# A change to a kernel

A Trainium2 kernel in raw Bass. Each change is traced through the code before it is run; then its result is given, and at the end why.

## The inputs

From the reference program:

~~~python
D_MODEL = 1024
BATCH = 1
SEQ = 1024
DEPTH = 2
DEC_BATCH = 1
DEC_SEQ = 64
PAST_LEN = 1024
CHUNK = 64
D_MIX = D_MODEL
A_WIDTH = D_MIX // 2
A_BLOCKS = 8
A_BLOCK_W = A_WIDTH // A_BLOCKS
CONV_W = 4
LRU_C = 8.0
B_HEAD_DIM = 64
B_WIDTH = D_MIX // 4
B_HEADS = B_WIDTH // B_HEAD_DIM
IDX_HEADS = 8
IDX_DIM = 32
TOPK_MAX = 256
C_HALF = 32
C_HEAD_DIM = 2 * C_HALF
C_WIDTH = D_MIX // 4
C_HEADS = C_WIDTH // C_HEAD_DIM
Q_BLOCK = 128
EPS = 1e-6
IN_SIZES = (A_WIDTH, A_WIDTH, B_WIDTH, B_WIDTH, B_WIDTH, B_WIDTH, IDX_HEADS * IDX_DIM, IDX_DIM, IDX_HEADS,
            C_WIDTH, C_WIDTH, C_WIDTH, C_WIDTH)
D_IN = sum(IN_SIZES)
kernel_name = 'hybrid_rglru_dsa_diffattn_stream_step'
~~~

The reference program's inputs, by name, type and shape:

~~~text
x_prompt: float32 [1, 1024, 1024]
x_sample: float32 [1, 64, 1024]
cache_a_conv: float32 [2, 1, 3, 512]
state_a_h: float32 [2, 1, 512]
cache_b_k: float32 [2, 1, 1024, 4, 64]
cache_b_v: float32 [2, 1, 1024, 4, 64]
cache_b_kidx: float32 [2, 1, 1024, 32]
cache_c_k: float32 [2, 1, 1024, 4, 64]
cache_c_v: float32 [2, 1, 1024, 4, 64]
norm_pre: float32 [2, 1024]
norm_post: float32 [2, 1024]
w_in: float32 [2, 1024, 3368]
w_out: float32 [2, 1024, 1024]
a_conv_w: float32 [2, 4, 512]
a_conv_b: float32 [2, 512]
a_rg_w: float32 [2, 8, 64, 64]
a_rg_b: float32 [2, 512]
a_in_w: float32 [2, 8, 64, 64]
a_in_b: float32 [2, 512]
a_lambda: float32 [2, 512]
c_lam_q1: float32 [2, 32]
c_lam_k1: float32 [2, 32]
c_lam_q2: float32 [2, 32]
c_lam_k2: float32 [2, 32]
c_subln: float32 [2, 64]
~~~

## The kernel

This version passes the check below. Parts that the changes do not touch are left out, as marked.

~~~python
import concourse.bass as bass
from concourse import mybir
from contextlib import ExitStack
DEPTH = 2
P = 128
DM = 1024
KT = DM // P
NPR, NSA = 1024, 64
N = NPR + NSA
NT = 9
SAMPLE = NT - 1
PAST = 1024
AW = 512
AJ = AW // P
# ... lines 15 to 26 left out
UW = 256
# ... lines 28 to 31 left out
RING = 2
# ... lines 33 to 35 left out
def rows(t):
    return P if t < SAMPLE else NSA
def width(t):
    return P * (t + 1) if t < SAMPLE else PAST + NSA
# ... lines 40 to 50 left out
SCORED = [t for t in range(NT) if width(t) > TOPK]
SC0, _at = {}, 0
for _t in SCORED:
    SC0[_t] = _at
    _at += width(_t)
SCW = _at
IXW = SCW // 2 + N
ORDER = [7, SAMPLE, 6, 0, 1, 2, 3, 4, 5]
BITS = 31
SPLITS = [6, 2, BITS - 8]
SHARED = 10
ACT_TILES = [6, 7, SAMPLE]
DVE_TILES = [t for t in SCORED if t not in ACT_TILES]
# ... lines 64 to 76 stand in the diff
ATT = [(t, kind, h) for t in ORDER for kind in "CB" for h in range(units_of(t, kind))]
NTH = [ORDER.index(t) for t, _, _ in ATT]
FIRST = [NTH.index(n) for n in range(NT)] + [len(ATT)]
FIRST_B = [FIRST[n] + 4 for n in range(NT)]
def maps_of(i):
    t, kind, _ = ATT[i]
    return 2 if kind == "C" and t != SAMPLE else 1
def last_map(n, kind):
    i = (FIRST_B[n] if kind == "C" else FIRST[n + 1]) - 1
    return ("qk", i, maps_of(i) - 1)
def proj_steps(t):
    return KT if t == SAMPLE else 2 * KT
# ... lines 89 to 92 left out
def schedule():
    units = ATT
    steps = []
    waiting = []
    finish = []
    hold = [FIRST[ORDER.index(SAMPLE) + 1] + FIRST_PROJ]
    begun = [0]
    def scores(i):
# ... lines 101 to 103 left out
        return [[("qk", i, m)] + ([("qk2", i, m)] if units[i][0] == SAMPLE else []) + [("exp", i, m)]
                for m in range(maps_of(i))]
    def take(i, most):
        new = []
        while waiting and most and i >= hold[0]:
            n, q = waiting.pop(0)
            new.append(("proj", n, q))
            most -= 1
            if q == proj_steps(ORDER[n]) - 1:
                new.append(("square", n))
                late = 2 if mix_place(n + 1) == mix_place(n) else 1
                finish.append((i + 1, n))
                if late == 2:
                    hold[0] = i + 2
        return new
    steps += sum(scores(0), []) + LAST_ROWS
    for i, (t, kind, h) in enumerate(units):
        nk = -(-width(t) // P)
        groups = [("tr", i, g) for g in range(-(-nk // 4))]
        rows_now = [("rows", finish.pop(0)[1])] if finish and finish[0][0] <= i else []
        quota = QUOTA.get(t, 0)
        pv = [("pv", i - 1)] if i else []
        div = [("div", i - 1)] if i else []
        n = NTH[i]
        ytr = []
        if i - FIRST[n] == YTR + 1 and n:
            ytr = [("ytr", n - 1)]
            waiting += [(n - 1, q) for q in range(proj_steps(ORDER[n - 1]))]
        nxt = scores(i + 1)
        one, two = (nxt + [[], []])[:2]
        own = [("comb", i)]
# ... lines 135 to 165 stand in the diff
    steps += new + [("rows", NT - 1)]
    return steps
def front():
    def mm(u, s, p):
        return [("mm", u, s, p, k) for k in range(KT)]
    steps = [("xt", 0), ("xt", 1), ("xt", 2)] + mm("iq", 0, 0) + [("xt", 3)] + mm("iq", 1, 0)
    steps += [("xt", 4), ("xt", 5)] + mm("iq", 0, 1) + [("xt", 6), ("xt", 7), ("xt", 8)] + mm("iq", 1, 1)
    steps += mm("iq", 0, 2) + mm("iq", 1, 2)
    for p in range(2):
        steps += mm("ik", 0, p)
# ... lines 176 to 184 left out
    steps += todo[:KT]
    todo = todo[KT:]
    steps += [("iw",), ("iqs", SCORED[0], 0), ("iqs", SCORED[0], 1)]
    credit = 0.0
    for t in SCORED:
        w = min(width(t), PAST)
        for h in range(HI):
            steps.append(("ix", t, h))
            credit += 0.25 + w / 960 - w / 2400
            if h in (3, 5) and t != SCORED[-1]:
                steps.append(("iqs", SCORED[SCORED.index(t) + 1], h // 4))
            while credit > 0.64 and todo:
                steps.append(todo.pop(0))
                credit -= 0.64
    steps.append(("ixr",))
    todo += [k for u in UNITS[6:10] for s in range(2) for p in range(3) for k in mm(u, s, p)]
    done = 0
    for k in todo:
        steps.append(k)
        if k[4] < KT - 1:
            continue
        done += 1
        steps += after_piece(done)
    for n, (u, g) in enumerate([(u, g) for u in UNITS[10:] for g in range(len(TMG))]):
        if ("tm", u, g) in LAST_ROWS:
            continue
        steps.append(("tm", u, g))
        steps += [("count", b) for b, at in enumerate(COUNTS_AT) if at == n]
    return steps
# ... lines 214 to 218 left out
PAD_C_AT = [FIRST_B[n] if ORDER[n] != SAMPLE else FIRST[n] + 1 for n in range(NT - 1)] + [None]
MAPS = [s for s in STEPS if s[0] == "qk"]
# ... lines 221 to 223 left out
XJOB = {k: n for n, k in enumerate([s for s in FRONT if s[0] in ("xt", "iw", "iqs", "ix", "ixr")])}
# ... lines 225 to 227 left out
TJOB = {k: n for n, k in enumerate([s for s in STEPS if s[0] in ("tr", "ytr")])}
COMBINED = [0 if maps_of(i) == 1 else sum(maps_of(k) == 2 for k in range(i + 1)) for i in range(len(ATT))]
def groups_of(i):
    return -(-(-(-width(ATT[i][0]) // P)) // 4)
def build(nc, x0, w_in, acst, gate_w, npost, w_out, ckT, kidxT, vcache,
# ... lines 233 to 238 left out
    with ctx:
# ... lines 240 to 251 left out
        r_xn, at_xn = region("r_xn", KT * N)
        r_qk, at_qk = region("r_qk", 8 * N)
        r_vg, at_vg = region("r_vg", NT * DM)
        r_ax, at_ax = region("r_ax", AJ * AXW)
        r_ag, at_ag = region("r_ag", AJ * N)
        r_ix, at_ix = region("r_ix", IXW)
        r_sc, at_sc = region("r_sc", SCW + 64)
        r_w, at_w = region("r_w", RING * KT * UW + 320)
# ... lines 260 to 266 left out
        chunk = sb("chunk", P, bf16)
# ... lines 268 to 271 left out
        sm = sb("sm", 256)
        smi = sb("smi", 32, i32)
        xnT = r_xn[:, :].rearrange("p (k n) -> p k n", k=KT)
        kTc = r_xn[:, 0:4 * PAST].rearrange("p (c n) -> p c n", c=4)
        vc = r_xn[:, 4 * PAST:8 * PAST].rearrange("p (k n) -> p k n", k=8)
        wo = r_xn[:, 0:KT * DM].rearrange("p (k n) -> p k n", k=KT)
        qk = r_qk[:, :].rearrange("p (c n) -> p c n", c=8)
# ... lines 279 to 281 left out
        xt = [r_vg[:, t * DM:(t + 1) * DM] for t in range(NT)]
        xsq = r_qk[:, 4 * N:4 * N + DM]
        rl = [r_vg[:, b * N:(b + 1) * N] for b in range(2)]
        ac = [r_vg[:, j * ACW:(j + 1) * ACW] for j in range(AJ)]
        tw = [r_vg[:, (AJ + j) * ACW:(AJ + j + 1) * ACW] for j in range(AJ)]
        tall = r_vg[:, AJ * ACW:2 * AJ * ACW]
        ax = [r_ax[:, j * AXW:(j + 1) * AXW] for j in range(AJ)]
# ... lines 289 to 291 left out
        ag = r_ag[:, :].rearrange("p (j n) -> p j n", j=AJ)
# ... lines 293 to 305 left out
        qb = [rounded("qb_" + b, 4 * P, at)[:, :].rearrange("p (g c n) -> p g c n", g=2, c=2)
              for b, at in (("hi", at_xn + 4 * KT * DM), ("lo", at_w + 4 * 3904))]
# ... lines 308 to 315 left out
        unsel = {t: ixh[:, SC0[t]:SC0[t] + width(t)] for t in SCORED}
        eqs = ixh[:, SCW:SCW + N]
        eqn = r_ix[:, :].bitcast(u16)[:, SCW + N:SCW + 2 * N]
        sc = {t: r_sc[:, SC0[t]:SC0[t] + width(t)] for t in SCORED}
        ex = [r_sc[:, b * N:(b + 1) * N] for b in range(4)]
        ring = [r_w[:, b * KT * UW:(b + 1) * KT * UW].rearrange("p (k n) -> p k n", k=KT) for b in range(RING)]
# ... lines 322 to 326 left out
        wg = r_res[:, :].rearrange("p (j g n) -> p j g n", j=AJ, g=2)
        res = r_res
        res2, gpost2 = (a[:, :].rearrange("p (s b) -> p s b", s=2) for a in (r_res, gpost))
        ssx, rsx = sm[:, 0:NT], sm[:, 16:16 + NT]
        iw = sm[:, 32:32 + NT * HI].rearrange("p (t h) -> p t h", t=NT)
        cnt, need = sm[:, 104:111], sm[:, 112:119]
        sp4, nsp8 = sm[:, 124:128], sm[:, 220:224]
        spt = sm[:, 128:144].rearrange("p (a j) -> p a j", a=4)
        lams = sm[:, 144:148]
        nlam = sm[:, 148:149]
        negm = sm[:, 152:156]
        den = sm[:, 156:160]
        rden = sm[:, 160:164]
        mixc = sm[:, 164:166]
        msc, rsc = sm[:, 168:172], sm[:, 172:176]
        sso, rso, sso2 = sm[:, 176:178], sm[:, 178:180], sm[:, 180:181]
        hl = sm[:, 184:192].rearrange("p (j g) -> p j g", j=AJ)
        cvl = sm[:, 192:216].rearrange("p (j g c) -> p j g c", j=AJ, g=2)
        lamp = sm[:, 216:217]
        v, smask, cb, kb = smi[:, 0:7], smi[:, 7:14], smi[:, 14:21], smi[:, 21:28]
        bits = sb("bits", 32, i32)
        limit, kbf, maskf = sm[:, 224:231], sm[:, 231:238], sm[:, 238:241]
        sti, maski = sm[:, 241:256].bitcast(i32), smi[:, 28:31]
# ... lines 350 to 358 left out
        def sem(name):
            s = ctx.enter_context(nc.semaphore(name))
            SEMS.append(s)
            return s
# ... lines 363 to 371 left out
        x_in = [sem("x_in%d" % t) for t in range(NT)]
        cst_in, wg_zero, wg_in = sem("cst_in"), sem("wg_zero"), sem("wg_in")
        w_ready = [sem("w_ready0"), sem("w_ready1")]
# ... lines 375 to 393 left out
        hl_ready = sem("hl_ready")
        sel_ready = sem("sel_ready")
        cand_ready, act_counted = sem("cand_ready"), sem("act_counted")
        lam_s, lam_e, lam_ready = sem("lam_s"), sem("lam_e"), sem("lam_ready")
        negm_ready, comb_ready = sem("negm_ready"), sem("comb_ready")
        yh_ready, y_ready = sem("yh_ready"), sem("y_ready")
        yT_ready = sem("yT_ready")
        sso_ready, rso_ready, res_ready = sem("sso_ready"), sem("rso_ready"), sem("res_ready")
        xres_in, half_out = sem("xres_in"), sem("half_out")
        cst_next, w_next = sem("cst_next"), sem("w_next")
# ... lines 404 to 410 stand in the diff
        diag_made = ctx.enter_context(nc.semaphore("diag_made"))
# ... lines 412 to 425 stand in the diff
                    ins = nc.vector.memset(sm[:, 224 + b:225 + b], float(2 ** (BITS - 1 - b)))
                ins.then_inc(bits_made, 1)
                dve.wait_ge(bits_made, 1)
                nc.vector.tensor_copy(bits[:, 0:BITS], sm[:, 224:224 + BITS]).then_inc(bits_made, 1)
                dve.wait_ge(setup, 4)
                idr = r_xn[:, 0:P]
                nc.vector.tensor_copy(idr, ident[:, :]).then_inc(setup, 1)
                dve.wait_ge(setup, 5)
                fold = r_xn[:, P:P + DI]
                nc.vector.tensor_tensor(fold, idr[:, 0:DI], idr[:, DI:2 * DI], ALU.add).then_inc(setup, 1)
                dve.wait_ge(setup, 6)
                nc.vector.tensor_tensor(fold, fold, idr[:, 2 * DI:3 * DI], ALU.add).then_inc(setup, 1)
                dve.wait_ge(setup, 7)
                nc.vector.tensor_tensor(fold, fold, idr[:, 3 * DI:4 * DI], ALU.add).then_inc(setup, 1)
                dve.wait_ge(setup, 8)
                for n, m in enumerate((selh, sell)):
                    nc.vector.memset(m[:, :].bitcast(f32), 0.0).then_inc(setup, 1)
                    dve.wait_ge(setup, 9 + 3 * n)
                    for g in (n, n + 2):
                        nc.vector.tensor_copy(m[:, DI * g:DI * (g + 1)], fold).then_inc(setup, 1)
            @block.gpsimd
            def _(pool):
                nc.gpsimd.memset(ident[:, :], 0.0).then_inc(setup, 1)
                nc.gpsimd.memset(diagm[:, :], 0.0).then_inc(setup, 1)
                nc.gpsimd.memset(mhalf[:, :], -0.5)
                nc.gpsimd.memset(chunk[:, :], 0.0).then_inc(setup, 1)
                pool.wait_ge(setup, 3)
                nc.gpsimd.memset(chunk[0:64, 64:128], 1.0)
                nc.gpsimd.affine_select(out=ident[:, :], in_=ident[:, :], compare_op=ALU.not_equal, fill=1.0,
                                        base=0, pattern=[[-1, P]], channel_multiplier=1).then_inc(setup, 1)
                nc.gpsimd.affine_select(out=diagm[:, :], in_=diagm[:, :], compare_op=ALU.not_equal, fill=MASKED,
                                        base=0, pattern=[[-1, P]], channel_multiplier=1).then_inc(diag_made, 1)
                nc.gpsimd.memset(diag2[:, :], 0.0).then_inc(diag_made, 1)
                pool.wait_ge(diag_made, 2)
                for h in range(2):
                    nc.gpsimd.tensor_copy(diag2[0:NSA, NSA * h:NSA * (h + 1)], diagm[0:NSA, 0:NSA])
        def on_slot(key, w=3 * BANK, r=P):
            slot = slot_ap[SLOT[key] % 2][0:r, :]
            if ATT[key[1]][0] != SAMPLE and SLOT[key] % 2:
                slot = slot[:, BANK:] if width(ATT[key[1]][0]) > BANK else ps[0:r, BANK:2 * BANK]
            return slot[:, 0:min(w, slot.shape[1])]
        def wait_filled(eng, key):
            n = SLOT[key]
            eng.wait_ge(filled[n % 2], n // 2 + 1)
# ... lines 470 to 509 left out
        def evac_pT(eng, copy, i, g):
            r, w = P, width(ATT[i][0])
# ... lines 512 to 522 left out
        def combine(dve, link, i, f):
            t, kind, h = ATT[i]
            r, w = P, width(t)
            vec = nc.vector
            for m in range(maps_of(i)):
                wait_drained(dve, ("qk", i, m))
            d = [den[0:r, (f + m) % 4:(f + m) % 4 + 1] for m in range(2)]
            rr = [rden[0:r, 2 * (i % 2) + m:2 * (i % 2) + m + 1] for m in range(2)]
            if kind == "B":
                link(vec.reciprocal(rr[0], d[0]))
                return
            if t == SAMPLE:
                link(vec.reciprocal(rr[0], d[0]))
# ... lines 536 to 547 stand in the diff
            vec = nc.vector
            dve.wait_ge(o_filled, i + 1)
            if n >= 2 and kind == "C" and h == 0:
                dve.wait_ge(t_filled, TJOB[("ytr", n - 2)] + 1)
            if kind == "C" and h == 0 and n >= 1:
                dve.wait_ge(y_ready, 2 * n - 1)
            col = (BW if kind == "C" else 0) + DC * h * (4 // units_of(t, kind))
            yy = yt[n % 2][0:r, col:col + DC]
            rr = rden[:, 2 * (i % 2):2 * (i % 2) + 1]
            if t < SAMPLE:
                vec.tensor_scalar(yy, obank[:, 0:DC], rr, None, ALU.mult).then_inc(o_drained, 1)
            elif kind == "C":
                link(vec.tensor_scalar(ysq[NSA:P, :], obank[NSA:P, 0:DC], rr[NSA:P, :], None, ALU.mult))
                link(vec.tensor_copy(ysq[0:NSA, :], ysq[NSA:P, :]))
                vec.scalar_tensor_tensor(yy, obank[0:NSA, 0:DC], rr[0:NSA, :], ysq[0:NSA, :], ALU.mult,
                                         ALU.add).then_inc(o_drained, 1)
            else:
                link(vec.tensor_scalar(ysq[NSA:P, :], obank[NSA:P, DC:2 * DC], rr[NSA:P, :], None, ALU.mult))
                link(vec.tensor_copy(yt[n % 2][0:NSA, col + DC:col + 2 * DC], ysq[NSA:P, :]))
                vec.tensor_scalar(yy, obank[0:NSA, 0:DC], rr[0:NSA, :], None, ALU.mult).then_inc(o_drained, 1)
# ... lines 568 to 571 left out
        for layer in range(DEPTH):
            x_from = y if layer else x0
            has_prev, has_next = layer > 0, layer + 1 < DEPTH
            base = 1 if has_prev else NT
            ended = None if has_next else ("rows", NT - 1)
            deferred = [("square", NT - 1), ("rows", NT - 1)] if has_next else []
            with nc.Block() as block:
                @block.sync
                def _(sp):
                    def load_next(t):
                        r0 = P * t
                        sp.dma_start(xt[t][0:rows(t), :], y[r0:r0 + rows(t), :]).then_inc(x_in[t], 16)
                    def load_unit(u):
                        if u >= RING:
                            wait_ring_filled(sp, UNIT_END[UNITS[u - RING]])
                        sp.dma_start(ring[u % RING], w_in[layer, u]).then_inc(w_ready[u % RING], 16)
                    if has_prev:
                        load_unit(1)
# ... lines 590 to 595 stand in the diff
                    for half in range(2):
                        hp = slice(64 * half, 64 * half + 64)
                        sp.dma_start(wg[hp, :, :, 64 * half:64 * half + 64], gate_w[layer, half])\
                          .then_inc(wg_in, 16)
                    load_unit(2)
                    sp.wait_ge(ikf_ready, 1)
                    sp.dma_start(o_ik[layer], ikf[0:DI, :]).then_inc(ik_stored, 16)
                    def keys_out(u):
                        for n, (uu, s, p) in enumerate(KPIECES):
                            if uu != u:
# ... lines 606 to 609 left out
                            sp.dma_start(o_k[layer, :, (2 if u == "ck" else 0) + s, c0:c0 + cn], kraw_st[b][:, 0:cn])\
# ... lines 611 to 633 left out
                    for u in range(3, len(UNITS)):
                        load_unit(u)
# ... lines 636 to 642 left out
                    sp.dma_start(kTc, ckT[layer]).then_inc(kc_in, 16)
                    sp.dma_start(vc, vcache[layer]).then_inc(kc_in, 16)
                    sp.wait_ge(cvl_done, AJ)
                    sp.dma_start(o_conv[layer], sm[:, 192:216]).then_inc(stored, 16)
                    sp.wait_ge(hl_ready, 1)
                    sp.dma_start(o_h[layer], sm[:, 184:192]).then_inc(stored, 16)
                    tokens_ready(sp)
                    for n, c in enumerate((0, 2)):
                        sp.dma_start(o_v[layer, n, 0:NPR].rearrange("(t p) n -> p t n", p=P),
                                     vg[:, 0:SAMPLE, c * BW:(c + 1) * BW]).then_inc(stored, 16)
                        sp.dma_start(o_v[layer, n, NPR:N], vg[0:NSA, SAMPLE, c * BW:(c + 1) * BW]).then_inc(stored, 16)
                    last = max(i for i, (t, _, _) in enumerate(ATT) if t == SAMPLE)
                    def finish(n):
                        t = ORDER[n]
                        r, r0 = rows(t), P * t
                        if n >= 1:
                            sp.wait_ge(res_ready, n)
                        sp.dma_start(xres[0:r, :], x_from[r0:r0 + r, :]).then_inc(xres_in, 16)
                    def store(n):
                        t = ORDER[n]
                        r, r0 = rows(t), P * t
                        sp.wait_ge(res_ready, n + 1)
                        sp.dma_start(y[r0:r0 + r, :], res[0:r, :]).then_inc(y_stored, 16)
                    if has_prev:
                        sp.wait_ge(carry_stored, 16)
                    sp.wait_ge(sel_ready, len(SCORED))
                    sp.dma_start(gpost, npost[layer]).then_inc(gpost_in, 16)
                    finish(0)
                    for s in STEPS:
                        if s[0] == "qk" and s[2] == 0:
                            n = NTH[s[1]]
                            if s[1] == PAD_C_AT[n] and n + 1 in STACKED:
# ... lines 675 to 683 stand in the diff
                                sp.wait_ge(res_ready, NT)
                                sp.dma_start(y[r0:r0 + P, 0:BANK], res[:, 0:BANK]).then_inc(y_stored, 16)
                                sp.wait_ge(end_ready, 1)
                                sp.dma_start(y[r0:r0 + P, BANK:DM], res[:, BANK:DM]).then_inc(y_stored, 16)
                                continue
                            store(s[1])
                            if s[1] + 1 < NT:
                                finish(s[1] + 1)
                        elif s == ("pv", len(ATT) - 1) and has_next:
                            sp.wait_ge(o_filled, len(ATT))
# ... lines 694 to 696 left out
                            sp.dma_start(ring[0], w_in[layer + 1, 0]).then_inc(w_next, 16)
                            sp.dma_start(cst[:, :], acst[layer + 1]).then_inc(cst_next, 16)
                            for t in EARLY_X[1]:
                                load_next(t)
                    if has_next:
# ... lines 702 to 704 left out
                    sp.wait_ge(y_stored, 16 * (NT - len(deferred) // 2 + (0 if has_next else 1)))
                    sp.wait_ge(stored, 16 * 6)
                    sp.wait_ge(ik_stored, 16)
                @block.gpsimd
                def _(pool):
                    steps = [0]
                    def link(ins):
                        steps[0] += 1
                        ins.then_inc(pool_step, 1)
                        pool.wait_ge(pool_step, steps[0])
# ... lines 715 to 740 left out
                    for j in range(AJ):
# ... lines 742 to 744 left out
                    for j in range(AJ):
# ... lines 746 to 752 left out
                    pool.wait_ge(gx_done, AJ)
                    pool.wait_ge(root_ready, 1)
                    for j in range(AJ):
                        nc.gpsimd.tensor_tensor(ac[j], ac[j], tw[j], ALU.mult).then_inc(u_ready, 1)
                    for j in range(AJ):
# ... lines 758 to 765 left out
                    pool.wait_ge(ya_ready, AJ)
# ... lines 767 to 792 left out
                    def pad_c(n):
                        t, r = ORDER[n], rows(ORDER[n])
                        cols = slice(P * t, P * t + r)
                        if t == SAMPLE:
                            wait_filled(pool, last_map(n - 1, "C"))
                            for g in range(4):
                                rg = slice(CHALF * g, CHALF * (g + 1))
                                ins = nc.gpsimd.tensor_copy(qsc[rg, g // 2, :, g % 2, :],
                                                            qk[rg, QK0["cq"]:QK0["cq"] + 2, cols])
# ... lines 802 to 810 left out
                        for g in range(4):
                            rg = slice(CHALF * g, CHALF * (g + 1))
                            nc.gpsimd.tensor_copy(qc[0][rg, g // 2, g % 2, :, 0:r],
                                                  qk[rg, QK0["cq"]:QK0["cq"] + 2, cols]).then_inc(qc_hi, 1)
                            pool.wait_ge(qc_hi, 4 * len(before) + g + 1)
                        for g in range(4):
                            rg = slice(CHALF * g, CHALF * (g + 1))
                            nc.gpsimd.tensor_tensor(qc[1][rg, g // 2, g % 2, :, 0:r],
                                                    qk[rg, QK0["cq"]:QK0["cq"] + 2, cols],
# ... lines 820 to 822 left out
                    def pad_b(n):
                        t, r = ORDER[n], rows(ORDER[n])
                        cols = slice(P * t, P * t + r)
                        if t == SAMPLE:
                            wait_filled(pool, last_map(n - 1, "B"))
                            for g in range(2):
                                rg = slice(DB * g, DB * (g + 1))
                                ins = nc.gpsimd.tensor_copy(qsb[rg, :, g, :], qk[rg, QK0["bq"]:QK0["bq"] + 2, cols])
# ... lines 831 to 839 left out
                        for g in range(2):
                            rg = slice(DB * g, DB * (g + 1))
                            nc.gpsimd.tensor_copy(qb[0][rg, g, :, 0:r],
                                                  qk[rg, QK0["bq"]:QK0["bq"] + 2, cols]).then_inc(qb_hi, 1)
                            pool.wait_ge(qb_hi, 2 * len(before) + g + 1)
                        for g in range(2):
                            rg = slice(DB * g, DB * (g + 1))
                            nc.gpsimd.tensor_tensor(qb[1][rg, g, :, 0:r], qk[rg, QK0["bq"]:QK0["bq"] + 2, cols],
# ... lines 848 to 852 left out
                    for s in STEPS:
                        if s[0] == "qk" and s[2] == 0:
# ... lines 855 to 857 left out
                            if s[1] == FIRST[n] and n:
# ... lines 859 to 861 left out
                        if s[0] == "pv":
# ... lines 863 to 882 left out
                            if has_next and s[1] == len(ATT) - 1:
                                for k, tt in enumerate(EARLY_X[0]):
                                    root_x(tt, base + k + 1)
                        elif s[0] == "square":
# ... lines 887 to 890 left out
                            if ORDER[n] == SAMPLE or (n == NT - 1 and not has_next):
# ... lines 892 to 896 left out
                        elif s[0] == "rows":
# ... lines 898 to 909 left out
                            if has_next and n == NT - 2:
                                for k, tt in enumerate(EARLY_X[1] + [NEXT_LATE]):
                                    root_x(tt, base + len(EARLY_X[0]) + k + 1)
                @block.scalar
                def _(act):
                    def square_x(t, n, src):
# ... lines 916 to 918 left out
                        nc.scalar.activation(xsq[0:r, :], src[0:r, :], ACT.Square,
                                             accum_out=ssx[0:r, t:t + 1]).then_inc(ss_ready, 1)
                    if has_prev:
                        b = (NT - 1) % 2
                        nc.scalar.activation(xsq.rearrange("p (s b) -> p s b", s=2), mixbs[mix_place(NT - 1)], ACT.Square,
                                             accum_out=sso[:, b:b + 1]).then_inc(carry_sso, 1)
                    else:
                        for t in range(NT):
                            act.wait_ge(x_in[t], 16)
                            square_x(t, t + 1, xt[t])
# ... lines 929 to 937 left out
                    def evac_fm(u, s, p):
# ... lines 939 to 970 left out
                        elif u in ("ck", "bk"):
# ... lines 972 to 976 left out
                            if u == "bk" and s == p == 0:
                                act.wait_ge(h_ready, 2 * AJ)
# ... lines 979 to 986 left out
                        else:
                            scale = {"cq": CHALF ** -0.5, "bq": DB ** -0.5}.get(u, 1.0)
                            ins = nc.scalar.activation(qk[:, QK0[u] + s, c0:c0 + cn], src, ACT.Copy, scale=scale)
                        drains_ring(ins, key)
                    def weights_out():
                        key = ("iw",)
                        wait_x_filled(act, key)
                        nc.scalar.activation(sm[:, 32:32 + SAMPLE * HI], on_x(key, SAMPLE * HI), ACT.Copy)
                        drains_x(nc.scalar.activation(sm[0:NSA, 32 + SAMPLE * HI:32 + NT * HI],
# ... lines 996 to 1006 left out
                    def relu_out(key, n):
# ... lines 1008 to 1016 left out
                        r, w = rows(t), min(width(t), PAST)
# ... lines 1018 to 1043 left out
                    def rows_out(u, g):
# ... lines 1045 to 1047 left out
                        if u == UNITS[10] and g == 0:
                            act.wait_ge(ya_ready, AJ)
# ... lines 1050 to 1069 left out
                    for s in FRONT:
                        if s[0] == "mm" and s[4] == KT - 1:
                            evac_fm(s[1], s[2], s[3])
                        elif s[0] == "root":
                            act.wait_ge(m2_ready, AJ)
# ... lines 1075 to 1090 left out
                    for s in STEPS:
                        if s in deferred:
                            continue
                        if s[0] == "exp":
                            i, m = s[1], s[2]
                            r, w = P, width(ATT[i][0])
                            c = nmap % 4
                            act.wait_ge(negm_ready, nmap + 1)
                            if i >= 2:
                                last = TJOB[("tr", i - 2, groups_of(i - 2) - 1)]
                                act.wait_ge(t_filled, last + 1)
                            ins = nc.scalar.activation(ex[2 * (i % 2) + m][0:r, 0:w], on_slot(("qk", i, m), w, r), ACT.Exp,
                                                       bias=negm[0:r, c:c + 1], accum_out=den[0:r, c:c + 1])
                            drains(ins, ("qk", i, m))
                            nmap += 1
                        elif s[0] == "tm":
                            rows_out(s[1], s[2])
                        elif s[0] == "tr" and ATT[s[1]][1] == "C":
                            i, g = s[1], s[2]
                            evac_pT(act, nc.scalar.copy, i, g)
                        elif s[0] == "ytr":
                            n = s[1]
                            t = ORDER[n]
                            r = rows(t)
                            act.wait_ge(t_filled, TJOB[s] + 1)
                            src = tbank.rearrange("p (c n) -> p c n", c=4)[:, :, 0:r]
# ... lines 1117 to 1123 stand in the diff
                                act.wait_ge(res_ready, NT - 1)
                                square_x(NEXT_LATE, base + NT - 1, res)
                        elif s == ("div", len(ATT) - 1) and has_next:
                            for k, tt in enumerate(EARLY_X[0]):
                                act.wait_ge(x_in[tt], 16 if has_prev else 32)
                                square_x(tt, base + k + 1, xt[tt])
                        elif s[0] == "square":
                            n = s[1]
                            r = rows(ORDER[n])
                            halves = n == NT - 1 and not has_next
# ... lines 1134 to 1140 left out
                            if halves:
                                act.wait_ge(end_filled, 1)
                                nc.scalar.activation(mixsq2[:, 0, :], mixb[:, 0, :], ACT.Square,
                                                     accum_out=sso2[:, :])
                                act.wait_ge(mix_filled, n + 1)
                                nc.scalar.activation(mixsq2[:, 1, :], mixb[:, 1, :], ACT.Square,
                                                     accum_out=sso[:, n % 2:n % 2 + 1]).then_inc(sso_ready, 1)
                                continue
                            if ORDER[n] == SAMPLE:
                                act.wait_ge(y_stored, 16 * n)
                                nc.scalar.activation(res2[0:r, 1, :], mixb[NSA:P, 1, :], ACT.Copy).then_inc(half_out, 1)
                                nc.scalar.activation(mixsq2[0:r, 0, :], mixb[0:r, 0, :], ACT.Square,
                                                     accum_out=sso[0:r, n % 2:n % 2 + 1])
                                act.wait_ge(half_out, 1)
                                nc.scalar.activation(mixsq2[0:r, 1, :], res2[0:r, 1, :], ACT.Square,
                                                     accum_out=sso2[0:r, :]).then_inc(sso_ready, 1)
                                continue
                            nc.scalar.activation(mixsq2[0:r, :, :], mixb[0:r, :, :], ACT.Square,
                                                 accum_out=sso[0:r, n % 2:n % 2 + 1]).then_inc(sso_ready, 1)
                @block.vector
                def _(dve):
                    steps = [0]
                    def link(ins):
                        steps[0] += 1
                        ins.then_inc(dve_step, 1)
                        dve.wait_ge(dve_step, steps[0])
# ... lines 1167 to 1175 left out
                    lam = cst[:, C_LAM:C_LAM + AJ]
                    vec.scalar_tensor_tensor(spt[:, 0, :], lam, -1.0, lam, ALU.mult, ALU.max).then_inc(sp_e, 1)
                    def scale_x(t, n, src):
                        r = rows(t)
                        dve.wait_ge(rs_ready, n)
                        vec.tensor_scalar(xt[t][0:r, :], src[0:r, :], rsx[0:r, t:t + 1], None,
                                          ALU.mult).then_inc(xs_ready, 1)
                    if not has_prev:
                        scale_x(0, 1, xt[0])
                    for t in range(NT):
                        if not has_prev and t + 1 < NT:
                            scale_x(t + 1, t + 2, xt[t + 1])
# ... lines 1188 to 1195 left out
                        key = ("xt", t)
                        wait_x_filled(dve, key)
                        src = on_x(key, DM).rearrange("p (k n) -> p k n", k=KT)[:, :, 0:r]
                        g = cst[:, C_GPRE:C_GPRE + KT].unsqueeze(2).to_broadcast([P, KT, r])
# ... lines 1200 to 1206 left out
                    link(vec.reciprocal(q, q))
# ... lines 1208 to 1225 left out
                    for key in list(RINGJOB)[:2 * len(TOKENS) + 2]:
                        _, u, c, p = key
# ... lines 1228 to 1239 left out
                    for j in range(AJ):
# ... lines 1241 to 1247 left out
                    for t in SCORED:
                        r, w = rows(t), min(width(t), PAST)
# ... lines 1250 to 1274 left out
                    for j in range(AJ):
                        wait_unit(dve, "ax%d" % (j // 2), j % 2)
                        wcol = [cst[:, C_CONVW + AJ * k + j:C_CONVW + AJ * k + j + 1] for k in range(TAPS)]
# ... lines 1278 to 1284 left out
                    for t in SCORED:
                        if t != SAMPLE:
                            vec.memset(sc[t][0:64, width(t) - 64:width(t)], LOWEST)
# ... lines 1288 to 1298 left out
                    for c, t in enumerate(SCORED):
                        vec.memset(limit[:, c:c + 1], float(width(t) - TOPK * (2 if t in ACT_TILES else 1)))
# ... lines 1301 to 1332 left out
                    def settle():
                        va, sa = v[:, ND:NS], smask[:, ND:NS]
                        low, high, one, two, ca = (sti[:, 3 * q:3 * q + 3] for q in range(5))
# ... lines 1336 to 1339 left out
                        link(vec.tensor_tensor(one, low, carry, ALU.bitwise_and))
                        link(vec.tensor_tensor(low, low, m16, ALU.bitwise_and))
                        link(vec.tensor_tensor(high, va, mhi, ALU.bitwise_and))
                        link(vec.tensor_tensor(high, high, one, ALU.add))
                        link(vec.tensor_tensor(two, high, low, ALU.bitwise_or))
# ... lines 1345 to 1354 left out
                    dve.wait_ge(decay_done, AJ)
                    dve.wait_ge(gx_done, AJ)
# ... lines 1357 to 1371 left out
                    dve.wait_ge(h_ready, 2 * AJ)
# ... lines 1373 to 1402 left out
                    for s in STEPS:
# ... lines 1404 to 1424 left out
                        elif s[0] == "rows" and s not in deferred:
# ... lines 1426 to 1429 left out
                            if n == 0:
                                dve.wait_ge(gpost_in, 16)
# ... lines 1432 to 1457 left out
                def _(pe):
# ... lines 1459 to 1490 left out
                    def unit_in(u):
                        n = UNITS.index(u)
                        loaded = n // RING + (0 if has_prev and n % RING == 0 else 1)
                        if loaded:
                            pe.wait_ge(w_ready[n % RING], 16 * loaded)
                        return ring[n % RING]
                    def channels(u, s, p, k):
# ... lines 1498 to 1512 left out
                        if k == 0:
                            unit_in(u)
                            wait_ring_free(key)
                            if u == "iq":
                                t = min(3 * p + 2, SAMPLE)
                                wait_x_drained(pe, ("xt", t))
                                wait_x_drained(pe, ("xt", t - 1))
                        ins = nc.tensor.matmul(on_ring(key, cn), w[:, k, P * s:P * (s + 1)],
                                               xnT[:, k, c0:c0 + cn], start=(k == 0), stop=(k == KT - 1))
                        if k == KT - 1:
# ... lines 1523 to 1543 left out
                    def index(t, h):
# ... lines 1545 to 1551 left out
                        for c0, b0, cn in even_pieces(min(width(t), PAST)):
# ... lines 1553 to 1572 left out
                    def token_rows(u, g):
# ... lines 1574 to 1577 left out
                        if t0 == SAMPLE:
                            for k in range(KT):
                                for j in range(2):
                                    ins = nc.tensor.matmul(on_ring(key)[NSA * j:NSA * (j + 1), 0:BW // 2],
                                                           xnT[:, k, NPR:N], w[:, k, BW // 2 * j:BW // 2 * (j + 1)],
                                                           start=(k == 0), stop=(k == KT - 1))
                            fills_ring(ins, key)
                            return
                        for t in range(t0, t1):
                            for k in range(KT):
                                ins = nc.tensor.matmul(on_ring(key)[:, BW * (t - t0):BW * (t - t0 + 1)],
                                                       xnT[:, k, P * t:P * (t + 1)], w[:, k, :],
                                                       start=(k == 0), stop=(k == KT - 1))
                        fills_ring(ins, key)
                    for s in FRONT:
                        if s[0] == "xt":
# ... lines 1594 to 1596 left out
                        elif s[0] == "iw":
                            head_weights()
                            pe.wait_ge(setup, 14)
# ... lines 1600 to 1620 left out
                    for s in STEPS:
                        if s[0] in ("qk", "qk2"):
                            i, m = s[1], s[2]
                            t, kind, h = ATT[i]
                            r, w = P, width(t)
                            if t == SAMPLE and not seen_sample:
                                pe.wait_ge(kc_in, 32)
                                seen_sample = True
                            parts = pieces(w)
                            if t == SAMPLE:
                                parts = parts[:1] if s[0] == "qk" else parts[1:]
                            s = ("qk", i, m)
# ... lines 1633 to 1650 left out
                            for c0, cn in parts:
# ... lines 1652 to 1667 left out
                                elif diag:
                                    ins = nc.tensor.matmul(out[:, cn - P:cn], diagm[:, :], chunk[:, :],
# ... lines 1670 to 1674 left out
                        elif s[0] == "tr":
                            i, g = s[1], s[2]
                            r, w = P, width(ATT[i][0])
# ... lines 1678 to 1682 left out
                            elif g == 0:
                                wait_drained(pe, ("qk", i, 0))
# ... lines 1685 to 1689 left out
                        elif s[0] == "pv":
                            i = s[1]
                            t, kind, h = ATT[i]
                            r, w = P, width(t)
# ... lines 1694 to 1708 left out
                        elif s[0] == "ytr":
# ... lines 1710 to 1718 left out
                        elif s[0] == "proj":
                            n, part = s[1], s[2]
# ... lines 1721 to 1723 left out
                            if part == 0:
                                if same_place(n):
                                    pe.wait_ge(mix_drained, same_place(n)[-1] + 1)
                                if mix_place(n) == 2:
                                    wait_drained(pe, MAPS[-1])
                                    wait_drained(pe, MAPS[-2])
                                if not same_place(n):
                                    wide = FIRST[ORDER.index(SAMPLE) + (1 if n == 0 else 2)] - 1
                                    wait_drained(pe, ("qk", wide, 0))
                                    wait_drained(pe, ("qk", wide - 1, 0))
                                pe.wait_ge(t_drained, TJOB[("ytr", n)] + 1)
# ... lines 1735 to 1740 stand in the diff
                                for j in range(2):
                                    ins = nc.tensor.matmul(mixb[NSA * j:NSA * (j + 1), j, :], yk,
                                                           wo[:, k, BANK * j:BANK * (j + 1)],
                                                           start=(k == 0), stop=(k == KT - 1))
                            else:
                                half = part // KT
                                ins = nc.tensor.matmul(mixb[:, half, :], yk, wo[:, k, BANK * half:BANK * (half + 1)],
                                                       start=(k == 0), stop=(k == KT - 1))
                            if part == proj_steps(t) - 1:
                                ins.then_inc(mix_filled, 1)
                            elif n == NT - 1 and part == KT - 1 and not has_next:
# ... lines 1752 to 1755 left out
def kernel(x_prompt, x_sample, cache_a_conv, state_a_h, cache_b_k, cache_b_v, cache_b_kidx, cache_c_k, cache_c_v,
           norm_pre, norm_post, w_in, w_out, a_conv_w, a_conv_b, a_rg_w, a_rg_b, a_in_w, a_in_b, a_lambda,
# ... lines 1758 to 1770 left out
    w = np.asarray(w_in).reshape(L, KT, P, at).transpose(0, 2, 1, 3)
# ... lines 1772 to 1775 left out
    for u in UNITS:
        if u == "ik":
            fill = np.zeros((L, P, KT, UW - P - HI), f)
# ... lines 1779 to 1782 left out
    def channels(a, n):
        return np.asarray(a).reshape(L, n, AJ, P).transpose(0, 3, 1, 2)
    buf = np.asarray(cache_a_conv).reshape(L, 3, AJ, P).transpose(0, 3, 2, 1)
    init = np.array([[0.8 - 0.6 * math.exp(-0.3 * l), 1.0 - (0.8 - 0.6 * math.exp(-0.3 * l))] for l in range(L)], f)
    lamv = np.concatenate([np.asarray(a) for a in (c_lam_q1, c_lam_k1, c_lam_q2, c_lam_k2)], axis=1)
    acst = np.concatenate([
# ... lines 1789 to 1791 left out
        np.asarray(norm_pre).reshape(L, KT, P).transpose(0, 2, 1),
# ... lines 1793 to 1795 left out
    gate_w = gate_w.reshape(L, AJ, 2, 2, 64, 64).transpose(0, 2, 4, 1, 3, 5)
    def heads_first(a):
        return np.asarray(a).reshape(L, PAST, 2, P).transpose(0, 3, 2, 1)
    arrays = {
        "x0": np.concatenate([np.asarray(x_prompt)[0], np.asarray(x_sample)[0]], axis=0),
        "w_in": w_units,
# ... lines 1802 to 1804 left out
        "w_out": np.asarray(w_out).reshape(L, KT, P, DM).transpose(0, 2, 1, 3),
# ... lines 1806 to 1811 left out
    outs = {"y": (N, DM), "o_k": (L, P, 4, N), "o_ik": (L, DI, N), "o_v": (L, 2, N, BW),
            "o_conv": (L, P, AJ * 2 * 3), "o_h": (L, P, AJ * 2)}
# ... lines 1814 to 1819 left out
    o_conv = o_conv.reshape(L, P, AJ, 2, 3).transpose(3, 0, 4, 2, 1).reshape(2, L, 1, 3, AW)
    o_h = o_h.reshape(L, P, AJ, 2).transpose(3, 0, 2, 1).reshape(2, L, 1, AW)
# ... lines 1822 to 1830 left out
~~~

## The check

Each version is built for the chip and then run in the instruction-level simulator with its race detector on. The run must end, and the outputs must be finite and agree with the reference within bounds. A version can fail by a data race, a semaphore race, a deadlock, NaN or inf, wrong values, a read of memory that it has not written, or a refusal by the build. The simulator fills memory that was never written with NaN and refuses most reads of bytes that still belong to an earlier tile.

## Change 1, to the kernel above

~~~diff
--- before.py
+++ after.py
@@ -64,13 +64,14 @@
 ND = len(DVE_TILES)
 NS = len(SCORED)
 COUNTS_AT = [3, 4, 4, 5, 6, 6, 7, 8, 8, 9]
-FIRST_PROJ = 3
+FIRST_PROJ = 1
 QUOTA = {0: 3, 1: 2, 2: 2, 3: 3, 4: 2, 5: 2, 6: 1}
 YTR = 2
 NARROW_MIX = (1, 3)
 LATE, NEXT_LATE = ORDER[-1], ORDER[-2]
 EARLY_X = [[0, 1, 2], [t for t in range(3, NT) if t not in ORDER[-2:]]]
 NARROW_END = 7
+FIRST_X = 3
 LAST_ROWS = [("tm", "cv", 3), ("tm", "cv", 4)]
 def units_of(t, kind):
     return 2 if (t, kind) == (SAMPLE, "B") else 4
@@ -135,31 +136,34 @@
         plain = t == SAMPLE or kind == "B"
         if len(groups) == 1:
             head = one[:-1] + ytr + one[-1:] + own if plain else own + one[:-1] + ytr + one[-1:]
-            steps += head + take(i, 1) + pv + two + take(i, quota - 1) + groups + div + rows_now
+            soon = rows_now if width(t) > 2 * P else []
+            steps += head + take(i, 1) + pv + soon + two + take(i, quota - 1) + groups + div
+            steps += [] if soon else rows_now
         elif t == SAMPLE:
             ahead = []
             if i + 2 < len(units) and maps_of(i + 1) == maps_of(i + 2) == 1:
                 ahead = scores(i + 2)[0]
-            steps += one[:-1] + ytr + one[-1:] + own + rows_now + two[:-1]
+            early = i == FIRST[n]
+            steps += one[:-1] + ytr + ([] if early else one[-1:]) + own + rows_now + two[:-1]
             if ahead and len(ahead) == 3:
-                steps += groups[:1] + ahead[:1] + groups[1:2] + ahead[1:2] + groups[2:] + pv + ahead[2:] + div
+                steps += groups[:1] + (one[-1:] if early else []) + ahead[:1] + groups[1:2] + ahead[1:2] + groups[2:] + pv + ahead[2:] + div
             elif ahead:
                 steps += groups[:1] + ahead[:1] + groups[1:2] + pv + groups[2:] + ahead[1:] + div
             else:
                 steps += groups[:1] + two[-1:] + pv + groups[1:] + div
         elif plain:
-            steps += one[:-1] + ytr + one[-1:] + own + take(i, 1) + groups[:1] + two + rows_now
-            steps += take(i, quota - 1) + pv + div + groups[1:]
+            steps += one[:-1] + ytr + one[-1:] + own + take(i, 1) + groups[:1] + two
+            steps += take(i, quota - 1) + pv + div + groups[1:] + rows_now
         else:
             steps += own + one[:-1] + ytr + two[:-1] + take(i, 1) + groups[:1] + rows_now + one[-1:] + two[-1:]
             steps += take(i, quota - 1) + pv + div + groups[1:]
     last = len(units)
     hold[0] = last
     steps += [("pv", last - 1), ("div", last - 1)]
-    while waiting:
+    while len(waiting) > 2:
         hold[0] = last
-        steps += take(last, 2 * KT)
-    steps += [("ytr", NT - 1)] + [("rows", n) for _, n in finish]
+        steps += take(last, len(waiting) - 2)
+    steps += [("ytr", NT - 1)] + take(last, 2) + [("rows", n) for _, n in finish]
     waiting += [(NT - 1, q) for q in range(proj_steps(ORDER[-1]))]
     hold[0] = last
     new = take(last, 2 * KT)
@@ -404,7 +408,8 @@
         end_filled, end_scaled, end_ready = sem("end_filled"), sem("end_scaled"), sem("end_ready")
         carry_sso, carry_rso, carry_mix = sem("carry_sso"), sem("carry_rso"), sem("carry_mix")
         carry_res, carry_stored = sem("carry_res"), sem("carry_stored")
-        kc_in, wo_in, gpost_in = sem("kc_in"), sem("wo_in"), sem("gpost_in")
+        kc_in, gpost_in = sem("kc_in"), sem("gpost_in")
+        wo_in, wo_in2 = sem("wo_in"), sem("wo_in2")
         stored, y_stored, ik_stored = sem("stored"), sem("y_stored"), sem("ik_stored")
         setup = ctx.enter_context(nc.semaphore("setup"))
         bits_made = ctx.enter_context(nc.semaphore("bits_made"))
@@ -412,14 +417,15 @@
         with nc.Block() as block:
             @block.sync
             def _(sp):
-                for t in range(NT):
-                    r0 = P * t
-                    sp.dma_start(xt[t][0:rows(t), :], x0[r0:r0 + rows(t), :]).then_inc(x_in[t], 16)
+                for t in range(FIRST_X):
+                    sp.dma_start(xt[t][:, :], x0[P * t:P * (t + 1), :]).then_inc(x_in[t], 16)
                     if t == 1:
                         sp.dma_start(cst[:, :], acst[0]).then_inc(cst_in, 16)
-                    if t == 2:
-                        sp.dma_start(ring[0], w_in[0, 0]).then_inc(w_ready[0], 16)
-                sp.dma_start(ring[1], w_in[0, 1]).then_inc(w_ready[1], 16)
+                sp.dma_start(ring[0], w_in[0, 0]).then_inc(w_ready[0], 16)
+            @block.scalar
+            def _(act):
+                act.wait_ge(setup, 3)
+                nc.scalar.activation(sm[64:P, 200:201], chunk[64:P, 0:1], ACT.Square)
             @block.vector
             def _(dve):
                 for b in range(BITS):
@@ -536,12 +542,12 @@
                 r1 = rr[0][NSA:P, :]
                 link(vec.tensor_tensor(r1, r1, nlam[NSA:P, :], ALU.mult))
                 return
-            vec.reciprocal(rr[0], d[0])
             link(vec.reciprocal(rr[1], d[1]))
             cf = mixc[0:r, i % 2:i % 2 + 1]
             link(vec.tensor_scalar(cf, d[0], rr[1], nlam[0:r, :], ALU.mult, ALU.mult))
             e0, e1 = ex[2 * (i % 2)][0:r, 0:w], ex[2 * (i % 2) + 1][0:r, 0:w]
             vec.scalar_tensor_tensor(e0, e1, cf, e0, ALU.mult, ALU.add).then_inc(comb_ready, 1)
+            link(vec.reciprocal(rr[0], d[0]))
         def divide(dve, i, link):
             t, kind, h = ATT[i]
             n, r = NTH[i], rows(t)
@@ -590,6 +596,11 @@
                         r0 = P * LATE
                         sp.wait_ge(carry_res, 1)
                         sp.dma_start(y[r0:r0 + P, :], res[:, :]).then_inc(carry_stored, 16)
+                    else:
+                        for t in range(FIRST_X, NT):
+                            r0 = P * t
+                            sp.dma_start(xt[t][0:rows(t), :], x0[r0:r0 + rows(t), :]).then_inc(x_in[t], 16)
+                        load_unit(1)
                     for g in range(4):
                         sp.dma_start(ikc[DI * g:DI * (g + 1), :], kidxT[layer]).then_inc(ikc_in, 16)
                     sp.wait_ge(wg_zero, 1)
@@ -675,9 +686,12 @@
                                 cross_c(n + 1)
                             if s[1] == FIRST[n] and n in STACKED[1:]:
                                 cross_b(n)
+                        elif s == ("qk2", last, 0):
+                            wait_filled(sp, ("qk", last, 0))
+                            sp.dma_start(wo[:, 0:AJ, :], w_out[layer, :, 0:AJ, :]).then_inc(wo_in, 16)
                         elif s == ("pv", last):
                             sp.wait_ge(o_filled, last + 1)
-                            sp.dma_start(wo, w_out[layer]).then_inc(wo_in, 16)
+                            sp.dma_start(wo[:, AJ:KT, :], w_out[layer, :, AJ:KT, :]).then_inc(wo_in2, 16)
                         elif s[0] == "rows" and s not in deferred:
                             if s == ended:
                                 r0 = P * LATE
@@ -1117,7 +1131,8 @@
                             dst = yT4[:, t, :, 1, :, 0:r]
                             nc.scalar.activation(dst, src.rearrange("p (a c) n -> p a c n", a=2), ACT.Copy)\
                               .then_inc(t_drained, 1)
-                            if has_next and n == NT - 1:
+                        elif s == ("rows", NT - 2):
+                            if has_next:
                                 for k, tt in enumerate(EARLY_X[1]):
                                     act.wait_ge(x_in[tt], 16 if has_prev else 32)
                                     square_x(tt, base + len(EARLY_X[0]) + k + 1, xt[tt])
@@ -1735,6 +1750,8 @@
                             if n == 0 and part == 0:
                                 pe.wait_ge(wo_in, 16)
                                 pe.wait_ge(ya_ready, AJ)
+                            if n == 0 and part == AJ:
+                                pe.wait_ge(wo_in2, 16)
                             k = part % KT
                             yk = ag[:, k, P * t:P * t + r] if k < AJ else yTb[k - AJ][t][:, 0:r]
                             if t == SAMPLE:
~~~

### Trace

1. Hunks, in order.
- Constants: `FIRST_PROJ` goes from 3 to 1, and `FIRST_X = 3` is new.
- `schedule()`: moves `rows_now`, delays one sample `exp`, and keeps two projection steps until after `("ytr", NT - 1)`.
- Semaphores: adds `wo_in2`.
- Setup block: loads x tiles 0 to 2, `cst` and `ring[0]`; adds a ScalarE activation into `sm[64:P, 200:201]`.
- `combine`: moves `reciprocal(rr[0], d[0])` behind the combine and links it.
- Layer 0 sync: loads x tiles 3 to 8 and unit 1.
- `wo`: loads in two halves.
- ScalarE: moves the early squares from `ytr` 8 to `("rows", NT - 2)`.
- PE: waits for `wo_in2` at part 4 of n = 0.

2. Unit numbers. `ORDER` is 7, 8, 6, 0 to 5. Tile 7 holds units 0-7, the sample 8-13 (four C, two B), tile 6 14-21, then eight each: 22, 30, 38, 46, 54, 62 up to 69. So FIRST[2] = 14, and `hold` opens at 15 instead of 17.

3. Does n = 0 now project before its waits can be met? Part 0 comes in iteration 15. Its `wide` is FIRST[2] - 1 = 13, so PE waits for the drains of qk 13 and 12, whose `exp` steps stand earlier. `t_drained` for `("ytr", 0)` comes from iteration 11. All producers precede part 0 in the step list.

4. Does n = 1 start too soon? If it opens a new place, `wide` is FIRST[3] - 1 = 21. Tile 6 has quota 1, so units 15 to 21 issue 7 parts; units 22, 23, 24 add 9, making 16. n = 1 begins no earlier than 25, well after qk 21 in iteration 20. No wait on an unissued map arises.

5. Is the first `wo` half safe? `wo[:, 0:AJ, :]` is `r_xn` columns 0 to 4095, exactly `kTc`; `vc` is 4096 to 8191. The last reader of `kTc` is sample unit 13, whose two score parts share the key `("qk", 13, 0)`. Sync waits `wait_filled(sp, ("qk", last, 0))`, value n // 2 + 1, one count per key. The incrementing line is left out, but the `exp` reads the full width through that slot, so the count must stand for both parts. The PSUM page of the Trainium skill says matmuls start and complete in program order, so earlier sample scores have finished too. The buffers in the omitted lines cannot be checked; `qb_hi` lies at byte 4*8192, past `wo`.

6. The second half overwrites `vc` after `o_filled` reaches last + 1 = 14, as the whole did before. PE reads `wo[:, k]` with k = part % 8; k = 4 is first reached at n = 0, part 4, where `wo_in2` 16 is waited for. Parts come in order, so later tiles follow. Each semaphore carries one DMA per layer, and `wo_in2` is created by `sem`, so it joins `SEMS` as `wo_in` does. Could sync's new block starve PE? Sync walks the same step list, and everything before `qk2` 13 on PE asks only for earlier sync steps.

7. Setup activation. The increments of `setup` up to 3 are the GpSimd memsets of ident, diagm and chunk; the fourth follows GpSimd's own wait for 3, and VectorE adds only after 4. So 3 has one meaning. It reads `chunk[64:P, 0:1]`, written by that memset; the following memset touches partitions 0 to 63 only. Its output column lies in `cvl`, clear of VectorE's columns 224 and up, and `cvl` is filled later for `o_conv`. It increments nothing, so `setup` 14 on PE stands. Partition 64 on both operands is legal for ScalarE.

8. Loads. Layer 0 takes the `else` of `if has_prev`: tiles 3 to 8, each `x_in[t]` +16, then `load_unit(1)`, where 1 < RING so no wait. ScalarE waits `x_in[t]` 16 per tile; PE wants `w_ready[1]` 16. These are issued before sync's first blocking wait, `wg_zero`. Tile 8 uses `rows(t)` = 64. Each load appears exactly once.

9. `combine`. rr[0] is first read by `divide(i)`, later on VectorE, after the link's wait. The cf operation needs only d[0], rr[1], linked, and nlam, not rr[0]. Can ScalarE overwrite d[0] first? Its column recurs four maps later, for unit i + 2, whose `exp` waits for `negm_ready` from VectorE; those scores enter the list in iteration i + 1, behind the linked reciprocal. Closed.

10. Sample branch, `early` only at i = 8. `ahead` is `scores(10)[0]`, three steps, so the branch that reinserts `one[-1:]` is the one taken; `exp` 9 is not lost. PE's transpose group 0 waits for qk 8's drain, ScalarE evacuates it, then `exp` 9 runs on a map already issued. qk 10 reuses the slot of qk 8, already drained.

11. `soon`, tiles 2 and 3. The rows step now comes after `pv` i-1 but before `div` i-1. VectorE's rows could wait for GpSimd, while GpSimd at `pv` might wait for that very `div`. Is such a cycle shown? Without holds, n = 3 ends at 42 and has rows at 43, and n = 4 ends at 48 with rows at 49. The half-tile ends would be `pv` 41, 45, 49 and 53, handled in iterations 42, 46, 50 and 54: no coincidence here. Holds depend on the omitted `mix_place`. The square is also a whole iteration earlier, and GpSimd has a square step where the root may be made. The GpSimd lines are left out, so no fault is shown, but this is the least closed place.

12. `rows_now` at the end of the plain branch stays inside its iteration, behind `div`. A late = 2 tile keeps `hold` at i + 2, past rows in i + 1. Re-entry to a place two tiles later needs at least 8 parts in between.

13. The tail. n = 7 enters at 65 and takes at most 10 of 16 parts by 69, so some remain. The loop leaves two, parts 14 and 15, with `hold` reset to last. `take(last, 2)` is evaluated before the list over `finish`, so `("rows", 7)` is emitted, after its square. n = 6 ends around 64, so its rows still precede `("pv", 69)`, where sync reloads tile 3.

14. ScalarE at `("rows", 7)` waits `res_ready` 8, produced by GpSimd's rows 7 behind VectorE's rows 7, which needs square 7. Left at `ytr` 8, that wait would now have preceded square 7 and locked; moved, square 7 precedes it. GpSimd's `root_x` for these tiles sits in its own rows 7 step, so it meets the squares. `xsq` lies in `qk`, whose last score is long done.

15. Weighing. No certain fault was met. The riskiest new access is the early DMA of `wo[:, 0:AJ, :]` over `kTc`, closed by `wait_filled(sp, ("qk", last, 0))` and PE's order. The residual risk is a hang from step 11's reordering, resting on unseen GpSimd lines. The forecast is a pass.

Verdict before the run: it passes the check (chance of passing: 80 in 100).

### Result

The version passed the check.

## Why change 1 passed

A near version failed with a semaphore race:

~~~text
SemaphoreRace: PE (I-6163) waits for semaphore $206 wo_in >= 16, which can be met by SP (I-331) (incremented it to 16) and also by SP (I-339) (incremented it to 32): on hardware the wait may pass after either.
~~~

From that version to this one:

~~~diff
--- before.py
+++ after.py
@@ -409,5 +409,6 @@
         carry_sso, carry_rso, carry_mix = sem("carry_sso"), sem("carry_rso"), sem("carry_mix")
         carry_res, carry_stored = sem("carry_res"), sem("carry_stored")
-        kc_in, wo_in, gpost_in = sem("kc_in"), sem("wo_in"), sem("gpost_in")
+        kc_in, gpost_in = sem("kc_in"), sem("gpost_in")
+        wo_in, wo_in2 = sem("wo_in"), sem("wo_in2")
         stored, y_stored, ik_stored = sem("stored"), sem("y_stored"), sem("ik_stored")
         setup = ctx.enter_context(nc.semaphore("setup"))
@@ -691,5 +692,5 @@
                         elif s == ("pv", last):
                             sp.wait_ge(o_filled, last + 1)
-                            sp.dma_start(wo[:, AJ:KT, :], w_out[layer, :, AJ:KT, :]).then_inc(wo_in, 16)
+                            sp.dma_start(wo[:, AJ:KT, :], w_out[layer, :, AJ:KT, :]).then_inc(wo_in2, 16)
                         elif s[0] == "rows" and s not in deferred:
                             if s == ended:
@@ -1131,5 +1132,6 @@
                             nc.scalar.activation(dst, src.rearrange("p (a c) n -> p a c n", a=2), ACT.Copy)\
                               .then_inc(t_drained, 1)
-                            if has_next and n == NT - 1:
+                        elif s == ("rows", NT - 2):
+                            if has_next:
                                 for k, tt in enumerate(EARLY_X[1]):
                                     act.wait_ge(x_in[tt], 16 if has_prev else 32)
@@ -1750,5 +1752,5 @@
                                 pe.wait_ge(ya_ready, AJ)
                             if n == 0 and part == AJ:
-                                pe.wait_ge(wo_in, 32)
+                                pe.wait_ge(wo_in2, 16)
                             k = part % KT
                             yk = ag[:, k, P * t:P * t + r] if k < AJ else yTb[k - AJ][t][:, 0:r]
~~~

The change splits one `w_out` load into two. PE needs the first half at n = 0, part 0, and the second at part 4, while sync issues the second DMA after `o_filled` without waiting for the first to land. The split holds because each half has its own semaphore: `pe.wait_ge(wo_in, 16)` pairs with the `wo[:, 0:AJ, :]` load, and `pe.wait_ge(wo_in2, 16)`, at `part == AJ`, with the `wo[:, AJ:KT, :]` load.

The near version counted both on `wo_in`, with waits for 16 and 32. The message says that 16 can be met by either SP increment, and the only printed increments of `wo_in` are those of the two halves, so PE could read the first half before it had landed. The rule comes from the message. The Trainium skill's DMA page agrees: two DMAs in flight on one semaphore can fill each other's count, and its advice is one semaphore per in-flight slot.

The memory is free too: the first half covers columns 0 to 4095 of `r_xn`, exactly `kTc`, and follows `wait_filled(sp, ("qk", last, 0))`.

The near version also kept the early squares at `ytr` 8. Their `res_ready` wait needs rows 7, and so square 7, which ScalarE reaches only later. That points to a likely deadlock behind the race, not run.

On a chip. No chip run of this version is shown, and a pass in the simulator leaves that open.

The trace in hindsight. One detail of step 9 is false: behind a tile's last C unit the B units have one map each, so the column of d[0] recurs at unit i + 3, not i + 2; its conclusion holds all the more. Step 6 decided it: one DMA per semaphore and layer, with the wait for `wo_in2` at part 4; step 5 closed the overwrite of `kTc`. Step 14 rightly saw why the squares had to move. Recounted and holding: first units 14 and 22, `hold` at 15, `wide` 13 and 21, n = 3 ending at 42 and n = 4 at 48 without holds, at most 10 parts of n = 7 by unit 69.

Step 11 left GpSimd's order open, and steps 5, 10 and 12 lean on left-out lines (the increment of `filled`, `SLOT`, `mix_place`). The run settles these doubts for the checker: no hang and no race appeared.

To carry over. When one load is split into two DMAs that can be in flight together and the consumer waits for the first alone, check that each DMA has its own semaphore. When a schedule step moves, check that no engine now waits, ahead of its own later step, for something that depends on that step.
